# A change to a kernel

A Trainium2 kernel in raw Bass. Each change is traced through the code before it is run; then its result is given, and at the end why.

## The inputs

From the reference program:

~~~python
D_MODEL = 1024
BATCH = 1
SEQ = 256
DEPTH = 2
DEC_BATCH = 8
DEC_SEQ = 8
PAST_LEN = 2048
PAGE_SIZE = 128
N_META = 16
MIX_WIDTH = D_MODEL
POOL_WIDTH = MIX_WIDTH // 2
CONV_WIDTH = MIX_WIDTH - POOL_WIDTH
POOL_WINDOWS = (2, 4, 8, 16)
N_POOL_GROUPS = len(POOL_WINDOWS)
POOL_GROUP = POOL_WIDTH // N_POOL_GROUPS
POOL_BUF = max(POOL_WINDOWS) - 1
CONV_KERNEL = 31
CONV_BUF = CONV_KERNEL - 1
IN_COLS = POOL_WIDTH + 2 * CONV_WIDTH
D_FF = ((8 * D_MODEL // 3 + 255) // 256) * 256
N_EXPERTS = 8
TOP_K = 2
EXPERT_FF = 7 * D_MODEL // 2
N_DENSE = (DEPTH + 1) // 2
N_MOE = DEPTH // 2
RMS_EPS = 1e-6
LN_EPS = 1e-5
kernel_name = 'hybrid_pool_conformer_conv_decoder_step'
_drawn_inputs = setup_inputs
def setup_inputs(seed: int = 0) -> dict:
    key = jax.random.key(seed)
    ks = jax.random.split(key, 24)
    f32 = jnp.float32
    def nrm(k, shape, scale):
        return jax.random.normal(k, shape, f32) * scale
    return {
        'x_prompt': nrm(ks[0], (BATCH, SEQ, D_MODEL), 1.0),
        'x_sample': nrm(ks[1], (DEC_BATCH, DEC_SEQ, D_MODEL), 1.0),
        'state_pool': nrm(ks[2], (DEPTH, DEC_BATCH, POOL_BUF, POOL_WIDTH), 1.0),
        'state_conv': nrm(ks[3], (DEPTH, DEC_BATCH, CONV_BUF, CONV_WIDTH), 0.5),
        'meta_tokens': nrm(ks[4], (N_META, D_MODEL), 1.0),
        'norm1_g': 1.0 + nrm(ks[5], (DEPTH, D_MODEL), 0.02),
        'w_in': nrm(ks[6], (DEPTH, D_MODEL, IN_COLS), D_MODEL ** -0.5),
        'pool_w': nrm(ks[7], (DEPTH, N_POOL_GROUPS, POOL_GROUP, POOL_GROUP), POOL_GROUP ** -0.5),
        'pool_scale': 1.0 + nrm(ks[8], (DEPTH, POOL_WIDTH), 0.02),
        'conv_dw_w': nrm(ks[9], (DEPTH, CONV_KERNEL, CONV_WIDTH), CONV_KERNEL ** -0.5),
        'conv_dw_b': nrm(ks[10], (DEPTH, CONV_WIDTH), 0.02),
        'conv_ln_g': 1.0 + nrm(ks[11], (DEPTH, CONV_WIDTH), 0.02),
        'conv_ln_b': nrm(ks[12], (DEPTH, CONV_WIDTH), 0.02),
        'conv_pw_w': nrm(ks[13], (DEPTH, CONV_WIDTH, CONV_WIDTH), CONV_WIDTH ** -0.5),
        'w_out': nrm(ks[14], (DEPTH, MIX_WIDTH, D_MODEL), MIX_WIDTH ** -0.5),
        'norm2_g': 1.0 + nrm(ks[15], (DEPTH, D_MODEL), 0.02),
        'ffn_w_gate': nrm(ks[16], (N_DENSE, D_MODEL, D_FF), D_MODEL ** -0.5),
        'ffn_w_up': nrm(ks[17], (N_DENSE, D_MODEL, D_FF), D_MODEL ** -0.5),
        'ffn_w_down': nrm(ks[18], (N_DENSE, D_FF, D_MODEL), D_FF ** -0.5),
        'router_w': nrm(ks[19], (N_MOE, D_MODEL, N_EXPERTS), D_MODEL ** -0.5),
        'moe_w_gate': nrm(ks[20], (N_MOE, N_EXPERTS, D_MODEL, EXPERT_FF), D_MODEL ** -0.5),
        'moe_w_up': nrm(ks[21], (N_MOE, N_EXPERTS, D_MODEL, EXPERT_FF), D_MODEL ** -0.5),
        'moe_w_down': nrm(ks[22], (N_MOE, N_EXPERTS, EXPERT_FF, D_MODEL), EXPERT_FF ** -0.5),
        'final_norm_g': 1.0 + nrm(ks[23], (D_MODEL,), 0.02),
    }
def setup_inputs(seed=0):
    import zlib
    import numpy as np
    out = dict(_drawn_inputs(seed))
    spreads = {}
    factors = {}
    for name, (base, spread) in spreads.items():
        noise = np.random.default_rng([zlib.crc32(name.encode()), seed]).standard_normal(out[name].shape)
        drawn = base * np.exp(spread * noise) if base else spread * noise
        out[name] = jnp.asarray(drawn.astype(out[name].dtype))
    for name, factor in factors.items():
        out[name] = (out[name] * factor).astype(out[name].dtype)
    return out
~~~

## The kernel

This version passes the check below. Parts that the changes do not touch are left out, as marked.

~~~python
from contextlib import ExitStack
import concourse.bass as bass
from concourse import mybir
F32 = mybir.dt.float32
F32R = mybir.dt.float32r
I32 = mybir.dt.int32
U32 = mybir.dt.uint32
ALU = mybir.AluOpType
ACT = mybir.ActivationFunctionType
ds = bass.ds
P = 128
MM_BANKS = 6
# ... lines 13 to 16 left out
def hybrid_trunk(nc, x_prompt, x_sample, state_pool, state_conv, meta_tokens, norm1_g, w_in, pool_w,
# ... lines 18 to 20 left out
    D = x_prompt.shape[2]
    SEQ, META = x_prompt.shape[1], meta_tokens.shape[0]
    DB, DS = x_sample.shape[0], x_sample.shape[1]
# ... lines 24 to 30 left out
    EF = moe_w_gate.shape[3]
    KD = D // P
    TP = META + SEQ
    T = TP + DB * DS
    TT = T // 3
# ... lines 36 to 40 left out
    PSEG, CSEG = PB + TP, CB + TP
    PS1, CS1 = PB + DS, CB + DS
    PEXT, CEXT = PSEG + DB * PS1, CSEG + DB * CS1
# ... lines 44 to 61 left out
    NJ = EF // 512
    ES = 6 * NJ
    assert ES % RAW == 0
    NSEL = NE + 6
    def gate_slot(j):
        return 0 if j == 0 else 6 * j - 2
    def up_slot(j):
        return gate_slot(j) + 2
    def down_slot(j):
        return 6 * j + 8 if j < NJ - 1 else 6 * j + 4
# ... lines 72 to 93 left out
    with ExitStack() as ctx:
        def sem(name):
            return ctx.enter_context(nc.semaphore(name))
        def sb(name, shape, dt=F32, at=ctx):
            return at.enter_context(nc.sbuf_tensor(name, shape, dt))
# ... lines 99 to 102 left out
        ident = sb("ident", [P, P])
        ones = sb("ones", [P, P])
        before = sb("before", [P, P])
# ... lines 106 to 121 left out
        tap_hi = sb("tap_hi", [P, L * KC * TAPS], F32R, dense)
        tap_lo = sb("tap_lo", [P, L * KC * TAPS], F32, dense)
        x_hi = sb("x_hi", [P, KD, T], F32R, dense)
        x_lo = sb("x_lo", [P, KD, T], F32R, dense)
        rstd = sb("rstd", [P, T], F32, dense)
        scratch = sb("scratch", [P, 4, T], F32, dense)
        nrm_a, nrm_t = scratch[:, 0, :], scratch[:, 1, :]
        sqs, sq = scratch[:, 2, :], scratch[:, 3, :]
        mixer = ExitStack()
        m_hi = sb("m_hi", [P, KD, T], F32R, mixer)
        m_lo = sb("m_lo", [P, KD, T], F32R, mixer)
        pool_ext = sb("pool_ext", [P, NG, PEXT], F32, mixer)
        win_sum = sb("win_sum", [P, 2, PEXT], F32, mixer)
        conv_ext = sb("conv_ext", [P, KC, CEXT], F32, mixer)
        y = sb("y", [P, KC, T], F32, mixer)
        z = sb("z", [P, 4, T], F32, mixer)
        y_pool = sb("y_pool", [P, NG, T], F32, mixer)
        mixer.close()
        spread_in = scratch[0:TT, 0, :]
        e_hi = m_hi[:, KC:, :].rearrange("p k t -> p (k t)")[:, 0:3 * CSEG].rearrange("p (c t) -> p c t", c=3)
        e_lo = m_lo[:, KC:, :].rearrange("p k t -> p (k t)")[:, 0:3 * CSEG].rearrange("p (c t) -> p c t", c=3)
        ffn = ExitStack()
        f_hi = sb("f_hi", [P, NFT, T], F32R, ffn)
        f_lo = sb("f_lo", [P, NFT, T], F32R, ffn)
        gs, us = scratch[:, 0:2, :], scratch[:, 2:4, :]
        ffn.close()
        first = ExitStack()
        x_tok = sb("x_tok", [TT, 3, D], F32, first)
        par_rows = sb("par_rows", [64, P], F32, first)
        dw_rows = sb("dw_rows", [TAPS, L, CW], F32, first)
        first.close()
        dense.close()
# ... lines 154 to 160 stand in the diff
        xg_lo = sb("xg_lo", [P, KD, P], F32R, moe)
        act_s = sb("act_s", [P, 512], F32, moe)
        act_f = sb("act_f", [P, 512], F32, moe)
        ft_hi = sb("ft_hi", [P, 4, P], F32R, moe)
        ft_lo = sb("ft_lo", [P, 4, P], F32R, moe)
        o_hi = sb("o_hi", [P, D], F32R, moe)
        o_lo = sb("o_lo", [P, D], F32R, moe)
        sel = sb("sel", [TT, 3, P], F32R, moe)
        sel_t = sb("sel_t", [P, T], F32R, moe)
        slot_gate = sb("slot_gate", [P, 1], F32, moe)
        lg = sb("lg", [TT, 3, NE], F32, moe)
        top = sb("top", [TT, 3, 8], F32, moe)
        top_i = sb("top_i", [TT, 3, 8], U32, moe)
        top_f = sb("top_f", [TT, 3, 2], F32, moe)
        gt = sb("gt", [TT, 3, 4], F32, moe)
        hot1 = sb("hot1", [TT, 3, NE], F32, moe)
        hot2 = sb("hot2", [TT, 3, NE], F32, moe)
        hot = sb("hot", [TT, 3, NE], F32, moe)
        gates = sb("gates", [TT, 3, 2, NE], F32, moe)
        posm = sb("posm", [TT, 3, NE], F32, moe)
        posc = sb("posc", [TT, 3, 2, NE], F32, moe)
        POS = sb("POS", [TT, 3, NSEL], F32, moe)
        GT = sb("GT", [TT, 3, NSEL], F32, moe)
        cnt = sb("cnt", [P, NE], F32, moe)
        over = sb("over", [P, 2, NE], F32, moe)
        n_chunks = sb("n_chunks", [P, NE], F32, moe)
        key = sb("key", [P, 2, NE], F32, moe)
        pick = sb("pick", [P, 6, 2 * NE], F32, moe)
        prod = sb("prod", [P, 6, 2 * NE], F32, moe)
        key_sum = sb("key_sum", [P, 1], F32, moe)
        prod3 = sb("prod3", [TT, 3, 2 * NE], F32, moe)
        eids_f = sb("eids_f", [P, 8], F32, moe)
        table_load = sb("table_load", [1, 1], F32, moe)
        eids = sb("eids", [P, 8], I32, moe)
        ps = ctx.enter_context(nc.psum_tensor("ps", [P, 8, 512], F32))
        SUM_BANK, TOKEN_SUMS = ps[:, 6, 0:T], ps[0:TT, 7, 0:3]
        G_, U_, T_, X0, X1, X2 = (ps[:, i, :] for i in (0, 1, 2, 5, 6, 7))
        D_ = ps[:, 3:5, :]
        landed = [sem(f"landed{i}") for i in range(RAW)]
        hi_done, lo_done, w_used = sem("hi_done"), sem("lo_done"), sem("w_used")
        mm_done, evac = sem("mm_done"), sem("evac")
        consts = sem("consts")
        x_landed, par_landed, past_landed = sem("x_landed"), sem("par_landed"), sem("past_landed")
        x_hi_done, x_lo_done = sem("x_hi_done"), sem("x_lo_done")
        sq_ready, sums_done, sums_read = sem("sq_ready"), sem("sums_done"), sem("sums_read")
        ext_zero = sem("ext_zero")
        z_scaled, tanh_done, v_done = sem("z_scaled"), sem("tanh_done"), sem("v_done")
        pooled, pooled_hi, pooled_lo = sem("pooled"), sem("pooled_hi"), sem("pooled_lo")
        m_hi_done = sem("m_hi_done")
        e_hi_done, e_lo_done, y_ready = sem("e_hi_done"), sem("e_lo_done"), sem("y_ready")
        pool_lo_done = sem("pool_lo_done")
        tap_hi_done, tap_lo_done = sem("tap_hi_done"), sem("tap_lo_done")
        diag_hi_done, diag_lo_done, factors_done = sem("diag_hi_done"), sem("diag_lo_done"), sem("factors_done")
        ln_centred, ln_sq = sem("ln_centred"), sem("ln_sq")
        ln_scaled, ln_act, ln_lo = sem("ln_scaled"), sem("ln_act"), sem("ln_lo")
        sq_pair, sq_sum = sem("sq_pair"), sem("sq_sum")
        packed = sem("packed")
        rw_landed, conv_step = sem("rw_landed"), sem("conv_step")
        gate_scaled, silu_done = sem("gate_scaled"), sem("silu_done")
        f_ready, f_hi_done, f_lo_done = sem("f_ready"), sem("f_hi_done"), sem("f_lo_done")
        state_stored = sem("state_stored")
        gb_landed, hn_sq = sem("gb_landed"), sem("hn_sq")
        rwg_done, logits_done, hot_done, ranks_done = sem("rwg_done"), sem("logits_done"), sem("hot_done"), sem("ranks_done")
        gap_done, exp_done, hn_done, hn_hi_done, hn_lo_done = (sem(n) for n in ("gap_done", "exp_done", "hn_done", "hn_hi_done", "hn_lo_done"))
        tok_rstd = sem("tok_rstd")
        routed, extra_done = sem("routed"), sem("extra_done")
        top_done, route_step = sem("top_done"), sem("route_step")
        sel_ready, gather_done, xg_hi_done, xg_lo_done = (sem(n) for n in ("sel_ready", "gather_done", "xg_hi_done", "xg_lo_done"))
# ... lines 229 to 234 stand in the diff
        def h_group(i, k):
            return GROUP[[("x", k), ("wout", 0, k), ("down", k)][i]] + 1
        def token_pieces():
            out = []
            for name, start, n in (("meta", 0, META), ("prompt", META, SEQ), ("sample", TP, DB * DS)):
                at = start
                while at < start + n:
                    m = min(start + n, (at // TT + 1) * TT) - at
                    out.append((at // TT, at % TT, m, name, at - start))
                    at += m
            return out
        PIECES = token_pieces()
        SRC = {"meta": meta_tokens, "prompt": x_prompt[0], "sample": x_sample.rearrange("a b d -> (a b) d")}
        DST = {"prompt": y_prompt[0], "sample": y_sample.rearrange("a b d -> (a b) d")}
        def samples(ap):
            return ap.rearrange("p (b t) -> p b t", b=DB)
        def state_dsts(l):
            return [(pool_s[l].rearrange("b r d -> (b r) d"), DB * PB),
                    (conv_s[l, 0:HB].rearrange("b r d -> (b r) d"), DB * PB),
                    (conv_s[l, HB:DB].rearrange("b r d -> (b r) d"), DB * PB),
                    (pool_p[l, 0], PB), (conv_p[l, 0], CB)]
        SUMS = {name: i for i, name in enumerate(
            [("norm", 0), ("spread norm", 0), ("mean", 0), ("var", 0), ("spread var", 0), ("norm", 1),
             ("norm", 2), ("spread norm", 2), ("mean", 1), ("var", 1), ("spread var", 1)])}
        def raw_slot(i):
            return raw[:, i % RAW, :]
        def blk(w, k0, nk, c0, nc_):
            return w[k0 * P:(k0 + nk) * P, c0:c0 + nc_].rearrange("(k p) n -> p k n", p=P), nk, nc_
        def dense_slots():
            out = []
            for l in range(L):
                out += [blk(w_in[l], 0, KD, 256 * s, 256) for s in WIN_ORDER[:5]]
# ... lines 267 to 271 left out
                if l == 0:
# ... lines 273 to 275 left out
                    for c, parts in enumerate(DOWN_PARTS):
# ... lines 277 to 326 left out
        for j in range(NJ):
            PASS_USED[gate_slot(j) + 1] = (g_done, NJ, j + 1)
            PASS_USED[up_slot(j) + 1] = (u_done, NJ, j + 1)
        PASS_USED[down_slot(NJ - 1) + 1] = (d_done, 1, 2)
# ... lines 331 to 344 left out
        def split_hi_dense(act, n):
            r, hi, lo = parts(n, slot_size(n))
            if is_diag(n):
# ... lines 348 to 354 left out
                for j in range(taps):
                    at = (l * KC + c) * TAPS + a + j
                    nc.scalar.activation(lo[:, j * P:(j + 1) * P], ident[:], ACT.Copy, scale=tap_lo[:, at:at + 1]
# ... lines 358 to 362 left out
            nc.scalar.activation(hi, r, ACT.Copy).then_inc(hi_done, 1)
# ... lines 364 to 373 left out
        def split_hi_pass(act, p, i):
# ... lines 375 to 378 left out
            nc.scalar.activation(hi, r, ACT.Copy).then_inc(hi_done, 1)
# ... lines 380 to 385 left out
        def _(sp):
# ... lines 387 to 390 left out
            for n, (src, nk, ncol) in enumerate(SLOTS):
# ... lines 392 to 396 left out
                sp.dma_start(dst, src).then_inc(landed[n % RAW], 16)
            def load_expert(p, e):
                for j in range(NJ):
                    todo = [(gate_slot(j) + i, moe_w_gate, i, j) for i in (0, 1)]
                    todo += [(up_slot(j) + i, moe_w_up, i, j) for i in (0, 1)]
                    for jj in ([j - 1] if j else []) + ([j] if j == NJ - 1 else []):
                        todo += [(down_slot(jj) + i, moe_w_down, i, jj) for i in (0, 1)]
                    for i, w, half, jj in todo:
# ... lines 405 to 407 left out
                        if w is moe_w_down:
                            src = we[:, (4 * jj + 2 * half) * P:(4 * jj + 2 * half + 2) * P, :]
                            src = src.rearrange("a (k p) n -> p (a k) n", p=P)
                            dst = raw_slot(n).rearrange("p (k n) -> p k n", k=2)
                        else:
                            src = we[:, 4 * half * P:4 * (half + 1) * P, 512 * jj:512 * (jj + 1)]
                            src = src.rearrange("a (k p) n -> p (a k) n", p=P)
                            dst = raw_slot(n).rearrange("p (k n) -> p k n", k=4)
                        sp.dma_start(dst, src).then_inc(landed[n % RAW], 16)
# ... lines 417 to 434 left out
        def _(pool):
# ... lines 436 to 440 left out
            link(nc.gpsimd.memset(ident[:], 0.0))
            link(nc.gpsimd.affine_select(out=ident[:], in_=ident[:], compare_op=ALU.not_equal, fill=1.0,
# ... lines 443 to 465 left out
            def diagonals(l, k):
# ... lines 467 to 472 left out
                nc.gpsimd.tensor_tensor(
                    w_hi[:, n % SPLIT, 0:taps * P].rearrange("p (k n) -> p k n", k=taps),
                    ident[:].unsqueeze(1).broadcast_to([P, taps, P]),
                    tap_hi[:, at:at + taps].bitcast(F32).unsqueeze(2).broadcast_to([P, taps, P]), ALU.mult
                ).then_inc(diag_hi_done, 1)
            def mixer_layer(l):
# ... lines 479 to 494 left out
                for g in POOL_ORDER:
# ... lines 496 to 501 left out
                    src, shift = pool_ext[:, g, :], 1
                    for s in range(g + 1):
                        dst = win_sum[:, s % 2, :]
                        lo = 2 * shift - 1
                        link(nc.gpsimd.tensor_tensor(dst[:, lo:PEXT], src[:, lo:PEXT],
                                                     src[:, lo - shift:PEXT - shift], ALU.add))
                        src, shift = dst, 2 * shift
                    mean, win = win_sum[:, (g + 1) % 2, :], WINDOWS[g]
                    link(nc.gpsimd.tensor_scalar(mean[:, PB:PEXT], src[:, PB:PEXT], 1.0 / win, 0.0,
                                                 ALU.mult, ALU.add))
                    link(nc.gpsimd.tensor_tensor(mean[:, PB:PB + win - 1], src[:, PB:PB + win - 1],
# ... lines 513 to 528 left out
                else:
                    pool.wait_ge(mm_done, GROUP[("pool", 1, POOL_ORDER[-1])] + 1)
                    for i, g in enumerate((norm2_g[1:2, :], final_norm_g.rearrange("(a d) -> a d", a=1))):
                        pool.dma_start(gb[:, i, :], g.broadcast_to([TT, D])
# ... lines 533 to 535 left out
                    for t in range(3):
                        pool.wait_ge(hn_sq, 6)
                        nc.gpsimd.tensor_tensor(hn[:, t, :], yt[:, t, :], gb[:, 0, :], ALU.mult).then_inc(hn_done, 1)
                for i, (dst, rows) in enumerate(state_dsts(l)):
# ... lines 540 to 550 left out
            pool.wait_ge(routed, 1)
# ... lines 552 to 573 left out
            for i in range(6):
                for src, dst in ((posc, POS), (gates, GT)):
                    for t in range(3):
                        link(nc.gpsimd.tensor_tensor(prod3[:, t, :], src[:, t].rearrange("p c e -> p (c e)"),
# ... lines 578 to 593 left out
        def split_hi_gu(act, i, s):
# ... lines 595 to 597 left out
            nc.scalar.activation(hi, r, ACT.Copy).then_inc(hi_done, 1)
# ... lines 599 to 603 left out
        def _(act):
# ... lines 605 to 612 left out
            def x_hi_parts(i, l, which, ks=range(KD)):
                for k in ks:
# ... lines 615 to 617 left out
                    nc.scalar.activation(x_hi[:, k, :], h[:, k, :], ACT.Copy, scale=col(l, which, k)
                                         ).then_inc(x_hi_done, 1)
            def mixer_layer(l):
                b = MIX_BASE[l]
                if l == 0:
                    x_hi_parts(0, 0, NG1)
                    nc.scalar.activation(tap_hi[:], params[:, 64:], ACT.Copy).then_inc(tap_hi_done, 1)
                split_to(b + 2)
                for half in (0, 1):
                    split_to(b + (S_DIAG if half else 3))
                    for i in (0, 1):
                        c = 2 * half + i
# ... lines 630 to 633 left out
                    for q, c in enumerate(PE_TILES):
                        if c // 2 == half:
                            act.wait_ge(v_done, 8 * l + 2 * c + 1)
                            nc.scalar.activation(e_hi[:, q, :], conv_ext[:, c, 0:CSEG], ACT.Copy
                                                 ).then_inc(e_hi_done, 1)
                def pooled_high(g):
                    q = POOL_ORDER.index(g)
                    act.wait_ge(pooled, NG * l + q + 1)
                    nc.scalar.activation(pooled_at(g)[0], y_pool[:, g, :], ACT.Copy).then_inc(pooled_hi, 1)
                def m_high(name, k, scale):
                    act.wait_ge(mm_done, GROUP[name] + 1)
                    nc.scalar.activation(m_hi[:, k, :], ps[:, GROUP[name] % MM_BANKS, 0:T], ACT.Copy, scale=scale
# ... lines 646 to 654 left out
                for c in range(KC):
# ... lines 656 to 662 left out
                    nc.scalar.activation(x_hi[:, c, :], z[:, c, :], ACT.Copy).then_inc(ln_act, 1)
# ... lines 664 to 679 left out
            def gate_up(i, uu, split):
# ... lines 681 to 686 left out
                for x in (0, 1):
                    act.wait_ge(f_ready, u * 2 + (x + 1))
                    nc.scalar.activation(f_hi[:, ds(u * 2 + x, 1), :], us[:, x:x + 1, :], ACT.Copy
                                         ).then_inc(f_hi_done, 1)
            with act.Fori(0, LOOPS) as i:
                for uu in range(3):
                    gate_up(i, uu, lambda s, i=i: split_hi_gu(act, i, s))
            split_at[0] = FFN_BASE + 6 * LOOPS + 2
            for uu in range(FU - 3 * LOOPS):
                gate_up(LOOPS, uu, lambda s: split_to(FFN_BASE + 6 * LOOPS + s))
            n = DOWN_BASE
            for c, ks in enumerate(DOWN_PARTS):
                for _ in ks:
                    split_to(n + 2)
                    n += 1
                x_hi_parts(2, 1, NG1, (2 * c, 2 * c + 1))
            mixer_layer(1)
            def token_squares(tiles, ready, done):
                for t, i in tiles:
                    ready(t, i)
                    q = 3 * i + t
                    nc.scalar.activation(hn[:, q // 2, 512 * (q % 2):512 * (q % 2 + 1)], yt[:, t, 512 * i:512 * (i + 1)],
                                         ACT.Square, accum_out=nt[0:TT, t, 2 + i:3 + i]).then_inc(done, 1)
            token_squares([(t, i) for i in (0, 1) for t in range(3)],
                          lambda t, i: act.wait_ge(evac, GROUP[("htok", t, i)] + 1), hn_sq)
            act.wait_ge(evac, GROUP[("state", 1, 0)])
            for i, (_, rows) in enumerate(state_dsts(1)):
                q = GROUP[("state", 1, i)]
                act.wait_ge(mm_done, q + 1)
                nc.scalar.activation(state_io[0:rows, i, :], ps[0:rows, q % MM_BANKS, :], ACT.Copy).then_inc(evac, 1)
            act.wait_ge(tok_rstd, 1)
            for t in range(3):
                act.wait_ge(hn_done, t + 1)
                nc.scalar.activation(hn_hi[:, t, :], hn[:, t, :], ACT.Copy, scale=nt[0:TT, t, 1:2]).then_inc(hn_hi_done, 1)
# ... lines 721 to 730 stand in the diff
                act.wait_ge(comb_read, p * 6 + 1)
                for i in (0, 1):
                    nc.scalar.activation(o_hi[:, 512 * i:512 * (i + 1)], D_[:, i, :], ACT.Copy, scale=slot_gate[:, 0:1]
                                         ).then_inc(o_hi_done, 1)
            def expert_pass(p):
                def after(i):
                    for j in range(NJ):
                        c = p * NJ + j
                        if i == gate_slot(j) + 1:
                            act.wait_ge(g_done, c + 1)
                            act.wait_ge(e_f, c + 1)
                            nc.scalar.activation(act_s[:], G_, ACT.Silu).then_inc(e_silu, 1)
                        if i == (up_slot(0) + 1 if j == 0 else down_slot(j - 1) + 1):
                            act.wait_ge(t_done, c + 2)
                            nc.scalar.activation(ft_hi[:], T_.rearrange("p (k s) -> p k s", k=4), ACT.Copy
# ... lines 746 to 751 stand in the diff
                    if i == 0:
# ... lines 753 to 758 stand in the diff
            n_over = act.value_load(eids[0:1, 6:7], min_val=0, max_val=5)
            with act.If(n_over > 0):
                with act.Fori(0, n_over) as i:
                    expert_pass(i + NE)
                act.nop()
            n_pass = n_over + NE
            out_hi(n_pass)
            token_squares([(t, i) for t in range(3) for i in (0, 1)],
                          lambda t, i: act.wait_ge(comb_read, n_pass * 6 + (2 * t + i + 2)), fin_sq)
        @block.vector
        def _(dve):
            split_to, split_at = splitter(dve, split_lo_dense)
            step = [0]
            def link(ins):
                step[0] += 1
                ins.then_inc(dve_step, 1)
                dve.wait_ge(dve_step, step[0])
            def bank(name):
                return ps[:, GROUP[name] % MM_BANKS, :]
            def made(name):
                dve.wait_ge(mm_done, GROUP[name] + 1)
            def rsqrt(a, yy, tt):
                link(nc.vector.tensor_scalar(yy.bitcast(I32), a.bitcast(I32), 1, None, ALU.logical_shift_right))
                link(nc.vector.tensor_scalar(yy.bitcast(I32), yy.bitcast(I32), -1.0, RSQRT_SEED, ALU.mult, ALU.add))
                for _ in range(3):
                    link(nc.vector.tensor_tensor(tt, yy, yy, ALU.mult))
                    link(nc.vector.scalar_tensor_tensor(tt, tt, -0.5, a, ALU.mult, ALU.mult))
                    link(nc.vector.scalar_tensor_tensor(yy, tt, 1.5, yy, ALU.add, ALU.mult))
            def rstd_from_sum(name, n, eps):
                dve.wait_ge(sums_done, SUMS[name] + 1)
                link(nc.vector.tensor_scalar(nrm_a, SUM_BANK, 1.0 / n, eps, ALU.mult, ALU.add))
                dve.sem_inc(sums_read, 1)
                rsqrt(nrm_a, rstd[:], nrm_t)
            def rstd_by_token(name, n, eps):
# ... lines 793 to 796 left out
                nc.vector.tensor_tensor(spread_in.rearrange("p (t n) -> p t n", t=3),
                                        ident[0:TT, 0:TT].unsqueeze(1).broadcast_to([TT, 3, TT]),
# ... lines 799 to 814 left out
            def mixer_layer(l):
                b = MIX_BASE[l]
                def conv(chains, taps):
                    for j in taps:
                        for c, pr in chains:
                            if pr:
                                src, dst = conv_ext[:, c, j:j + TP], y[:, c, 0:TP]
                            else:
                                src = samples(conv_ext[:, c, CSEG:CEXT])[:, :, j:j + DS]
                                dst = samples(y[:, c, TP:T])
                            if j == (PE_TAPS[-1] if pr and c == PE_TILES[-1] else 0):
                                ins = nc.vector.tensor_scalar(dst, src, tap(l, c, j), col(l, DWB, c), ALU.mult, ALU.add)
                            else:
                                dve.wait_ge(conv_step, conv_n[0] - len(chains) + 1)
                                ins = nc.vector.scalar_tensor_tensor(dst, src, tap(l, c, j), dst, ALU.mult, ALU.add)
# ... lines 830 to 844 left out
                rstd_by_token(("norm", 2 * l), D, 1e-6)
# ... lines 846 to 849 left out
                for half in (0, 1):
                    s0 = 2 * half
                    split_to(b + s0 + 2)
                    if half:
# ... lines 854 to 860 left out
                    if half:
# ... lines 862 to 868 left out
                    if half == 0:
# ... lines 870 to 881 left out
                    for i in (0, 1):
                        c = 2 * half + i
# ... lines 884 to 889 left out
                    dve.wait_ge(v_done, 8 * l + 4 * (half + 1))
                    dve.wait_ge(evac, GROUP[("past_conv", l, 1)] + 1)
                    for q, c in enumerate(PE_TILES):
                        if c // 2 == half:
# ... lines 894 to 926 left out
                def m_low(name, k, scale=None):
                    dve.wait_ge(m_hi_done, KD * l + M_ORDER.index(k) + 1)
                    src, hi = bank(name)[:, 0:T], m_hi[:, k, :].bitcast(F32)
                    ins = (nc.vector.tensor_tensor(m_lo[:, k, :], src, hi, ALU.subtract) if scale is None else
                           nc.vector.scalar_tensor_tensor(m_lo[:, k, :], src, scale, hi, ALU.mult, ALU.subtract))
# ... lines 932 to 991 left out
                if l == 0:
                    for i, (_, rows) in enumerate(state_dsts(0)):
# ... lines 994 to 998 left out
            rstd_from_sum(("norm", 1), D, 1e-6)
# ... lines 1000 to 1027 left out
            for c, ks in enumerate(DOWN_PARTS):
# ... lines 1029 to 1040 left out
            def rstd_tokens():
                link(nc.vector.tensor_tensor(nt[0:TT, :, 3], nt[0:TT, :, 3], nt[0:TT, :, 2], ALU.add))
                link(nc.vector.tensor_scalar(nt[0:TT, :, 0], nt[0:TT, :, 3], 1.0 / D, 1e-6, ALU.mult, ALU.add))
# ... lines 1044 to 1070 left out
            def hn_low(t):
                dve.wait_ge(hn_hi_done, t + 1)
                nc.vector.scalar_tensor_tensor(hn_lo[:, t, :], hn[:, t, :], nt[0:TT, t, 1:2], hn_hi[:, t, :].bitcast(F32),
                                               ALU.mult, ALU.subtract).then_inc(hn_lo_done, 1)
            hn_low(0)
            hn_low(1)
            dve.wait_ge(ranks_done, 1)
            link(nc.vector.scalar_tensor_tensor(posm[:].rearrange("p t e -> p (t e)"), ps[0:TT, 7, 0:3 * NE], 1.0,
                                                hot[:].rearrange("p t e -> p (t e)"), ALU.add, ALU.mult))
            link(nc.vector.tensor_scalar(posm[:], posm[:], -1.0, None, ALU.add))
            link(nc.vector.tensor_copy(POS[:, :, 0:NE], posm[:]))
            def select(p):
                for t in range(3):
                    nc.vector.tensor_scalar(sel[:, t, :], iota_slot[0:TT, :], POS[:, t, ds(p, 1)], None, ALU.is_equal
                                            ).then_inc(sel_ready, 1)
            select(0)
            hn_low(2)
            dve.wait_ge(evac, N_GROUPS)
            nc.vector.memset(sel_t[:].bitcast(F32), 0.0).then_inc(route_step, 1)
            nc.vector.memset(slot_gate[:], 0.0).then_inc(route_step, 1)
            nc.vector.memset(D_, 0.0).then_inc(route_step, 1)
            dve.wait_ge(exp_done, 1)
            link(nc.vector.tensor_scalar(gt[:, :, 2], gt[:, :, 1], 1.0, None, ALU.add))
            link(nc.vector.reciprocal(gt[:, :, 2], gt[:, :, 2]))
            link(nc.vector.tensor_tensor(gt[:, :, 3], gt[:, :, 1], gt[:, :, 2], ALU.mult))
            link(nc.vector.tensor_tensor(gates[:, :, 0, :], hot1[:], over_experts(gt[:, :, 2]), ALU.mult))
            link(nc.vector.tensor_tensor(gates[:, :, 1, :], hot2[:], over_experts(gt[:, :, 3]), ALU.mult))
            link(nc.vector.tensor_tensor(gates[:, :, 0, :], gates[:, :, 0, :], gates[:, :, 1, :], ALU.add))
            nc.vector.tensor_copy(gates[:, :, 1, :], gates[:, :, 0, :]).then_inc(route_step, 1)
            nc.vector.tensor_copy(GT[:, :, 0:NE], gates[:, :, 0, :]).then_inc(route_step, 1)
            nc.vector.tensor_copy(cnt[:], ps[:, 7, 3 * NE:4 * NE]).then_inc(route_step, 1)
            dve.wait_ge(route_step, 6)
            dve.sem_inc(routed, 1)
            dve.sem_inc(selt_read, 2)
            dve.sem_inc(d_done, 1)
# ... lines 1106 to 1112 stand in the diff
            def out_lo(p):
                for i in (0, 1):
                    dve.wait_ge(o_hi_done, p * 2 + (i + 1))
                    cols = slice(512 * i, 512 * (i + 1))
                    nc.vector.scalar_tensor_tensor(o_lo[:, cols], D_[:, i, :], slot_gate[:, 0:1],
                                                   o_hi[:, cols].bitcast(F32), ALU.mult, ALU.subtract).then_inc(o_lo_done, 1)
            def add_outputs(p, parts_):
                for i in parts_:
                    t, half = divmod(i, 2)
                    dve.wait_ge(comb_done, p * 6 + (i + 1))
                    cols = yt[:, t, 512 * half:512 * (half + 1)]
                    nc.vector.tensor_tensor(cols, cols, (X0, X1, X2)[i % 3][0:TT, :], ALU.add).then_inc(comb_read, 1)
            def hidden(c):
                dve.wait_ge(u_done, c + 1)
                dve.wait_ge(e_silu, c + 2)
                dve.wait_ge(t_done, c + 1)
                nc.vector.tensor_tensor(act_f[:], act_s[:], U_, ALU.mult).then_inc(e_f, 1)
            def expert_pass(p):
                def after(i):
                    for j in range(NJ):
                        c = p * NJ + j
                        if i == up_slot(j) + 1 and j:
                            hidden(c)
                        if i == (up_slot(0) + 1 if j == 0 else down_slot(j - 1) + 1):
                            dve.wait_ge(ft_hi_done, c + 1)
                            nc.vector.tensor_tensor(ft_lo[:], T_.rearrange("p (k s) -> p k s", k=4),
                                                    ft_hi[:].bitcast(F32), ALU.subtract).then_inc(ft_lo_done, 1)
                    if i == 0:
                        out_lo(p)
                    for q in range(3):
                        if i == up_slot(0) + 1 + q:
                            add_outputs(p, [q])
                        if i == down_slot(0) + 1 + q:
                            add_outputs(p, [3 + q])
                    if i == gate_slot(4) + 1:
                        dve.wait_ge(selt_done, p + 1)
                        nc.vector.tensor_copy(sel_t[:], X0[:, 0:T]).then_inc(selt_read, 1)
                        nc.vector.tensor_copy(slot_gate[:], X1[:, 0:1]).then_inc(selt_read, 1)
                    if i == gate_slot(4) + 1:
                        dve.wait_ge(extra_done, 1)
                        select(p + 1)
                for i in range(ES):
                    if i == up_slot(0) + 3:
                        hidden(p * NJ)
# ... lines 1157 to 1177 left out
        def _(pe):
# ... lines 1179 to 1193 left out
            def sums(name, rhs, ready, count):
# ... lines 1195 to 1197 left out
                for c, x in enumerate(rhs):
# ... lines 1199 to 1215 left out
            for k in range(KD):
                out = group(("x", k))
                for t in range(3):
                    ins = nc.tensor.transpose(out[:, TT * t:TT * (t + 1)], x_tok[:, t, P * k:P * (k + 1)], ident[0:TT, 0:TT])
# ... lines 1220 to 1222 left out
            nc.tensor.transpose(out[:, 0:64], par_rows[:], ident[0:64, 0:64])
            for l in range(L):
                for c in range(KC):
                    o = 64 + (l * KC + c) * TAPS
                    ins = nc.tensor.transpose(out[:, o:o + TAPS], dw_rows[:, l, P * c:P * (c + 1)], ident[0:TAPS, 0:TAPS])
# ... lines 1228 to 1241 left out
            def mixer_layer(l):
# ... lines 1243 to 1256 left out
                for g in range(NG):
                    ins = nc.tensor.transpose(out[:, n_rows * g:n_rows * (g + 1)], state_io[:, 0, P * g:P * (g + 1)],
                                              ident[0:n_rows, 0:n_rows])
                ins.then_inc(mm_done, 1)
                for i in (0, 1):
                    out = group(("past_conv", l, i))
                    for c in (0, 1):
                        for hb in (0, 1):
                            at = n_rows * (2 * c + hb)
                            ins = nc.tensor.transpose(out[:, at:at + n_rows],
                                                      state_io[:, 1 + hb, P * (2 * i + c):P * (2 * i + c + 1)],
                                                      ident[0:n_rows, 0:n_rows])
# ... lines 1269 to 1275 left out
                for q, c in enumerate(PE_TILES):
                    out = group(("conv", l, c))
                    pe.wait_ge(e_lo_done, len(PE_TILES) * l + q + 1)
                    for k, (first, end) in enumerate(DIAG_PARTS[q]):
# ... lines 1280 to 1322 left out
                for s in range(4):
# ... lines 1324 to 1338 left out
                    if l == 1 and m in HALF_DONE:
# ... lines 1340 to 1342 left out
                        for t in range(3):
                            out = group(("htok", t, i))
                            for k in range(4):
                                ins = nc.tensor.transpose(out[0:TT, P * k:P * (k + 1)],
                                                          h[:, 4 * i + k, TT * t:TT * (t + 1)], ident[:])
# ... lines 1348 to 1357 left out
                for i, (_, rows) in enumerate(state_dsts(l)):
                    out = group(("state", l, i))
                    for g in range(NG):
                        ins = nc.tensor.transpose(out[0:rows, P * g:P * (g + 1)], srcs[i](g), ident[:])
# ... lines 1362 to 1375 left out
                                      k == 0, k == KD - 1)
                        ins.then_inc(mm_done, 1)
            with pe.Fori(0, LOOPS) as i:
                for uu in range(3):
                    gate_up(i, uu)
            for uu in range(FU - 3 * LOOPS):
                gate_up(LOOPS, uu)
            n = DOWN_BASE
            for c, ks in enumerate(DOWN_PARTS):
                outs = [group(("down", 2 * c + i)) for i in (0, 1)]
                k0 = 0
                for part, nk in enumerate(ks):
                    split_ready(n)
                    hi, lo = dense_slot(n, 256)
                    pe.wait_ge(f_lo_done, min(k0 + nk, NFT))
                    for i in (0, 1):
                        for k in range(nk):
                            cols = slice(P * i, P * (i + 1))
                            ins = mm3(outs[i][:, 0:T], hi[:, k, cols], lo[:, k, cols], f_hi[:, k0 + k, :], f_lo[:, k0 + k, :],
                                      k0 + k == 0, k0 + k == NFT - 1)
                        if part == len(ks) - 1:
                            ins.then_inc(mm_done, 1)
                    if part < len(ks) - 1:
                        ins.then_inc(w_used, 1)
                    k0 += nk
                    n += 1
            mixer_layer(1)
            pe.wait_ge(hot_done, 1)
            for t in range(3):
                for u in range(t + 1):
                    nc.tensor.matmul(ps[0:TT, 7, NE * t:NE * (t + 1)], (before if u == t else ones)[0:TT, 0:TT],
                                     hot[:, u, :], start=(u == 0), stop=(u == t))
# ... lines 1408 to 1422 stand in the diff
                for i in outputs:
                    t, half = divmod(i, 2)
                    pe.wait_ge(comb_read, p * 6 + max(i - 1, 1))
                    for o in (o_hi, o_lo):
                        ins = nc.tensor.matmul((X0, X1, X2)[i % 3][0:TT, :], sel_t[:, TT * t:TT * (t + 1)],
                                               o[:, 512 * half:512 * (half + 1)], start=(o is o_hi), stop=(o is o_lo))
                    ins.then_inc(comb_done, 1)
            def expert_pass(p):
                def hidden(j, slot0, out, done):
                    for half in (0, 1):
                        i = slot0 + half
                        pe.wait_ge(lo_done, p * ES + (MOE_BASE + i + 1))
                        _, hi, lo = (x.rearrange("p (k n) -> p k n", k=4) for x in parts(MOE_BASE + i))
                        for k in range(4):
                            kk = 4 * half + k
                            ins = mm3(out, xg_hi[:, kk, :], xg_lo[:, kk, :], hi[:, k, :], lo[:, k, :], kk == 0, kk == 7)
                        ins.then_inc(done if half else w_used, 1)
                def down(j):
                    pe.wait_ge(ft_lo_done, p * NJ + (j + 2))
                    if j == 0:
                        pe.wait_ge(o_lo_done, p * 2 + 2)
                    for half in (0, 1):
                        i = down_slot(j) + half
                        pe.wait_ge(lo_done, p * ES + (MOE_BASE + i + 1))
                        _, hi, lo = (x.rearrange("p (k n) -> p k n", k=2) for x in parts(MOE_BASE + i))
                        for k in range(2):
                            for d in (0, 1):
                                cols = slice(512 * d, 512 * (d + 1))
                                kk = 2 * half + k
                                ins = mm3(D_[:, d, :], ft_hi[:, kk, :], ft_lo[:, kk, :], hi[:, k, cols], lo[:, k, cols],
                                          j == 0 and kk == 0, j == NJ - 1 and kk == 3)
                        ins.then_inc(d_done if j == NJ - 1 and half else w_used, 1)
                pe.wait_ge(xg_lo_done, p * 2 + 2)
                for j in range(NJ):
                    c = p * NJ + j
                    pe.wait_ge(e_silu, c + 1)
                    hidden(j, gate_slot(j), G_, g_done)
                    pe.wait_ge(e_f, c + 1)
                    hidden(j, up_slot(j), U_, u_done)
                    if j:
                        down(j - 1)
                    if j < 2:
                        combine(p, range(3 * j, 3 * j + 3))
                    pe.wait_ge(e_f, c + 2)
                    pe.wait_ge(ft_lo_done, c + 1)
                    for k in range(4):
                        ins = nc.tensor.transpose(T_[:, P * k:P * (k + 1)], act_f[:, P * k:P * (k + 1)], ident[:])
                    ins.then_inc(t_done, 1)
                    if j == 3:
                        pe.wait_ge(comb_read, p * 6 + 7)
                        for t in range(3):
                            nc.tensor.transpose(X0[:, TT * t:TT * (t + 1)], sel[:, t, :].bitcast(F32), ident[0:TT, 0:TT])
                        for t in range(3):
# ... lines 1476 to 1488 stand in the diff
            n_over = pe.value_load(eids[0:1, 6:7], min_val=0, max_val=5)
            with pe.If(n_over > 0):
                with pe.Fori(0, n_over) as i:
                    expert_pass(i + NE)
                pe.nop()
            combine(n_over + NE, range(6))
_INS = ['x_prompt', 'x_sample', 'state_pool', 'state_conv', 'meta_tokens', 'norm1_g', 'w_in', 'pool_w', 'pool_scale',
        'conv_dw_w', 'conv_dw_b', 'conv_ln_g', 'conv_ln_b', 'conv_pw_w', 'w_out', 'norm2_g', 'ffn_w_gate', 'ffn_w_up',
        'ffn_w_down', 'router_w', 'moe_w_gate', 'moe_w_up', 'moe_w_down', 'final_norm_g']
def kernel(**inputs):
    import numpy as _np
    import concourse.bacc as _bacc
    from concourse import mybir as _mybir
    from concourse.bass_utils import run_bass_kernel_spmd as _run
    nc = _bacc.Bacc("TRN2", target_bir_lowering=False, num_devices=1)
    arrays, args = {}, []
    for name in _INS:
        a = _np.ascontiguousarray(inputs[name])
        arrays[f"in_{name}_dram"] = a
        args.append(nc.dram_tensor(f"in_{name}_dram", a.shape, _mybir.dt.from_np(a.dtype), kind="ExternalInput").ap())
    layers, prompts = inputs["w_in"].shape[0], inputs["x_prompt"].shape[0]
    pool_state, conv_state = inputs["state_pool"].shape, inputs["state_conv"].shape
    outs = [inputs["x_prompt"].shape, inputs["x_sample"].shape,
            (layers, prompts) + tuple(pool_state[2:]), (layers, prompts) + tuple(conv_state[2:]),
            pool_state, conv_state]
    for i, shape in enumerate(outs):
        args.append(nc.dram_tensor(f"out_{i}_dram", tuple(shape), _mybir.dt.float32, kind="ExternalOutput").ap())
    hybrid_trunk(nc, *args)
    r = _run(nc, [arrays], core_ids=[0])
    return tuple(r.results[0][f"out_{i}_dram"] for i in range(len(outs)))
~~~

## The check

Each version is built for the chip and then run in the instruction-level simulator with its race detector on. The run must end, and the outputs must be finite and agree with the reference within bounds. A version can fail by a data race, a semaphore race, a deadlock, NaN or inf, wrong values, a read of memory that it has not written, or a refusal by the build. The simulator fills memory that was never written with NaN and refuses most reads of bytes that still belong to an earlier tile.

## Change 1, to the kernel above

~~~diff
--- before.py
+++ after.py
@@ -154,7 +154,8 @@
         moe = ctx
         gb = sb("gb", [TT, 2, D], F32, moe)
         yt = sb("yt", [TT, 3, D], F32, moe)
-        hn = sb("hn", [TT, 3, D], F32, moe)
+        hn_all = sb("hn", [P, 3, D], F32, moe)
+        hn, xs = hn_all[0:TT], hn_all[:, 0, :]
         hn_hi = sb("hn_hi", [TT, 3, D], F32R, moe)
         hn_lo = sb("hn_lo", [TT, 3, D], F32R, moe)
         xg_hi = sb("xg_hi", [P, KD, P], F32R, moe)
@@ -229,6 +230,7 @@
         g_done, u_done, e_silu, e_f, t_done, ft_hi_done, ft_lo_done, d_done = (
             sem(n) for n in ("g_done", "u_done", "e_silu", "e_f", "t_done", "ft_hi_done", "ft_lo_done", "d_done"))
         o_hi_done, o_lo_done, comb_done, comb_read = (sem(n) for n in ("o_hi_done", "o_lo_done", "comb_done", "comb_read"))
+        xs_done, x_turned = sem("xs_done"), sem("x_turned")
         selt_done, selt_read = sem("selt_done"), sem("selt_read")
         fin_sq, fin_out, stored = sem("fin_sq"), sem("fin_out"), sem("stored")
         dve_step, act_step, pool_step = sem("dve_step"), sem("act_step"), sem("pool_step")
@@ -721,10 +723,14 @@
             act.wait_ge(gap_done, 1)
             nc.scalar.activation(gt[:, :, 1], gt[:, :, 0], ACT.Exp).then_inc(exp_done, 1)
             def gathered_hi(p):
+                act.wait_ge(x_turned, p * 2 + 2)
+                for i, x in enumerate((X2, X0)):
+                    nc.scalar.activation(xg_hi[:, 4 * i:4 * i + 4, :], x.rearrange("p (k s) -> p k s", k=4), ACT.Copy
+                                         ).then_inc(xg_hi_done, 1)
+            def rows_copy(p):
                 act.wait_ge(gather_done, p * 2 + 2)
                 for i, x in enumerate((X0, X1)):
-                    nc.scalar.activation(xg_hi[:, 4 * i:4 * i + 4, :], x.rearrange("p (k s) -> p k s", k=4), ACT.Copy
-                                         ).then_inc(xg_hi_done, 1)
+                    nc.scalar.activation(xs[:, 512 * i:512 * (i + 1)], x, ACT.Copy).then_inc(xs_done, 1)
             def out_hi(p):
                 act.wait_ge(d_done, p + 1)
                 act.wait_ge(selt_read, p * 2 + 2)
@@ -746,6 +752,8 @@
                                                  ).then_inc(ft_hi_done, 1)
                     if i == 0:
                         out_hi(p)
+                    if i == gate_slot(NJ - 1):
+                        rows_copy(p + 1)
                 nc.scalar.activation(table_load[:], ones[0:1, 0:1], ACT.Silu)
                 for i in range(ES):
                     split_hi_pass(act, p, i)
@@ -753,6 +761,7 @@
                         gathered_hi(p)
                     else:
                         after(i - 2)
+            rows_copy(0)
             with act.Fori(0, NE) as p:
                 expert_pass(p)
             act.wait_ge(extra_done, 1)
@@ -1106,7 +1115,7 @@
             for s in (e_silu, e_f, t_done, ft_lo_done, comb_read):
                 dve.sem_inc(s, 1)
             def gathered_lo(p):
-                for i, x in enumerate((X0, X1)):
+                for i, x in enumerate((X2, X0)):
                     dve.wait_ge(xg_hi_done, p * 2 + (i + 1))
                     nc.vector.tensor_tensor(xg_lo[:, 4 * i:4 * i + 4, :], x.rearrange("p (k s) -> p k s", k=4),
                                             xg_hi[:, 4 * i:4 * i + 4, :].bitcast(F32), ALU.subtract).then_inc(xg_lo_done, 1)
@@ -1408,15 +1417,21 @@
             for u in range(3):
                 ins = nc.tensor.matmul(ps[:, 7, 3 * NE:4 * NE], ones[0:TT, :], hot[:, u, :], start=(u == 0), stop=(u == 2))
             ins.then_inc(ranks_done, 1)
-            def gather(p, half):
+            def gather(p):
                 pe.wait_ge(sel_ready, p * 3 + 3)
-                for m in range(4 * half, 4 * half + 4):
+                for half, out in enumerate((X0, X1)):
                     for t in range(3):
                         for src in (hn_hi, hn_lo):
-                            ins = nc.tensor.matmul((X0, X1)[half][:, P * (m % 4):P * (m % 4 + 1)],
-                                                   src[:, t, P * m:P * (m + 1)], sel[:, t, :],
+                            ins = nc.tensor.matmul(out, sel[:, t, :], src[:, t, 512 * half:512 * (half + 1)],
                                                    start=(t == 0 and src is hn_hi), stop=(t == 2 and src is hn_lo))
-                ins.then_inc(gather_done, 1)
+                    ins.then_inc(gather_done, 1)
+            def turn_rows(p):
+                pe.wait_ge(xs_done, p * 2 + 2)
+                for half, out in enumerate((X2, X0)):
+                    for k in range(4):
+                        m = 4 * half + k
+                        ins = nc.tensor.transpose(out[:, P * k:P * (k + 1)], xs[:, P * m:P * (m + 1)], ident[:])
+                    ins.then_inc(x_turned, 1)
             def combine(p, outputs):
                 pe.wait_ge(o_lo_done, p * 2 + 2)
                 pe.wait_ge(selt_read, p * 2 + 2)
@@ -1476,13 +1491,15 @@
                             ins = nc.tensor.matmul(X1[:, 0:1], sel[:, t, :].bitcast(F32), GT[:, t, ds(p, 1)],
                                                    start=(t == 0), stop=(t == 2))
                         ins.then_inc(selt_done, 1)
-                    if j >= NJ - 2:
+                    if j == NJ - 2:
                         pe.wait_ge(selt_read, p * 2 + 4)
-                        gather(p + 1, j - (NJ - 2))
+                        gather(p + 1)
+                turn_rows(p + 1)
                 down(NJ - 1)
             pe.wait_ge(hn_lo_done, 3)
-            gather(0, 0)
-            gather(0, 1)
+            gather(0)
+            pe.wait_ge(routed, 1)
+            turn_rows(0)
             with pe.Fori(0, NE) as p:
                 expert_pass(p)
             pe.wait_ge(extra_done, 1)
~~~

### Trace

1. Hunks in order.
- Allocation: `hn` [TT,3,D] becomes `hn_all` [P,3,D]. `hn` is its rows 0:TT, and `xs` is block 0 on all 128 rows.
- Semaphores: `xs_done` and `x_turned` are added.
- ACT: `gathered_hi` waits on `x_turned` and reads X2, X0. The new `rows_copy` waits on `gather_done` and writes X0, X1 into `xs`.
- ACT `after`: `rows_copy(p + 1)` at `gate_slot(NJ - 1)`.
- ACT: `rows_copy(0)` before the pass loop.
- DVE: `gathered_lo` reads X2, X0.
- PE: `gather(p)` writes both halves with `sel` stationary; the new `turn_rows` transposes `xs` into X2, X0.
- PE: one `gather(p + 1)` at j == NJ-2, `turn_rows(p + 1)` before `down(NJ - 1)`, and a prologue with a `routed` wait.

2. Shapes and space. T = 16+256+64 = 336, TT = 112, EF = 3584, NJ = 7, ES = 42. A row of `hn` stays at 3*1024*4 = 12288 bytes, and fewer partitions already reserved those bytes on all 128, so space does not grow. The partial index `hn_all[0:TT]` has the same form as `src[:, t]`, used on `posc`.

3. Arithmetic of the gather. `sel[:, t, :]` is [112,128] and stationary; `src[:, t, 512*half:...]` is [112,512] and moving; both are F32R. The output is [128 slots, 512 features], 2 KiB, one bank. Each half is one group of six matmuls: start at t=0 with `hn_hi`, stop at t=2 with `hn_lo`. By the Trainium skill's matmul page (`lhsT.T @ rhs`), row s holds token features for slot s. All 128 rows are written, zero where no token matches.

4. Arithmetic of the turn. Transposing `xs[:, P*m:P*(m+1)]` puts features of block m on partitions and slots in columns. X2 holds m = 0..3 and X0 holds 4..7. `gathered_hi` and `gathered_lo` both pair X2 with `xg[0:4]` and X0 with `xg[4:8]`. The operands are fp32 `xs` and fp32 `ident`, as for `act_f` into `T_`. The values match the old [feature, slot] layout.

5. Does `rows_copy(0)` overwrite live `hn`? ACT waits `gather_done` >= 2. PE reaches that only after `pe.wait_ge(hn_lo_done, 3)`, and each `hn_low(t)` waits `hn_hi_done` t+1, which itself follows `hn_done`. So Pool's writes, ACT's reads and DVE's reads of `hn` are all complete.

6. Rows 112..127 of `xs` lay under dense tensors. The dense work of PE precedes the gather in program order, DVE's precedes `hn_low`, and Pool's mixer precedes `hn_done`. The copy of 128 rows is the first access under the new name, and `turn_rows` waits `xs_done` 2 before reading. Their exact addresses are not printed; the chain covers the compute users visible.

7. Prologue banks. X2 is bank 7, which holds the ranks and counts. The reads are the `posm` instruction and `nc.vector.tensor_copy(cnt[:], ps[:, 7, ...])`. The latter is one of six `route_step` increments, and `routed` follows `dve.wait_ge(route_step, 6)`. `pe.wait_ge(routed, 1)` therefore precedes the first write to X2. X0 is rewritten only after `xs_done` 2, when ACT has read X0 and X1.

8. Prologue deadlock? DVE reaches `routed` after `exp_done`; ACT issues the Exp before `rows_copy(0)`. ACT then waits for `gather(0)`, which needs `sel_ready` 3 and `hn_lo_done` 3, both issued by DVE before the `exp_done` wait. PE waits for `routed` only after issuing the gather. No cycle.

9. First pass, p = 0. ACT at i = 0 waits `x_turned` 2, copies X2 then X0, with one `xg_hi_done` each. DVE reads X2 after count 1 and X0 after count 2, so the two engines never read one bank together. PE starts after `xg_lo_done` 2. Its combine later writes X0, X1 and X2: X0 and X2 were read by then, and X1 by `rows_copy`, covered by `xs_done`.

10. Late part of a pass. Slots: gate(5) = 28,29; up(5) = 30,31; down(4) = 32,33; gate(6) = 34,35. `after(i - 2)` reaches 34 at loop i = 36. Could ACT's stall there starve PE? `gather(p + 1)` sits at the end of j = 5 and needs weight slots up to 33. ACT has split 0..36 by then. It also needs `e_f` from `hidden` at 31, whose Silu is at `after(29)`. At i = 35, `after(33)` has already waited for the j = 5 transposes; only the gather remains. `selt_read` and `sel_ready` come from DVE at `gate_slot(4) + 1` = 23. Closed without a cycle.

11. `gather(p + 1)` now writes X1 one j earlier. The last reader of X1 is the `slot_gate` copy, counted in `selt_read`: 2 initially plus 2 per pass, so `p * 2 + 4` covers both copies of pass p. `sel` holds p+1, since `sel_ready` must reach 3(p+1)+3, and it stays until the next pass's `select`.

12. `turn_rows(p + 1)` before `down(6)`. The wait is `xs_done` 2(p+1)+2; for p = 0 that is 4, from the copies before the loop and at i = 36. X2's last user is add_outputs 5; PE at j == 3 waited `comb_read` 6p+7, which counts the initial 1 and all six adds. ACT's wait at i = 41 needs t_done of j = 6, issued before `turn_rows`. `down(6)` afterwards still gets its `ft_lo_done`.

13. `xg_hi` and `xg_lo` reuse. Pass p+1 writes them after `x_turned`, which PE raises after every `hidden` of pass p. The Trainium skill's TensorE page states that matmuls start and complete in program order, so those reads are done. `xs` reuse: `rows_copy(p + 1)` waits on a gather that follows `turn_rows(p)` on PE.

14. Last trip, p = 7, and with overflow p = 7+n_over. `rows_copy(p + 1)` and `turn_rows(p + 1)` still run, and the overflow loop starts with `gathered_hi(8)` matched at `x_turned` 18. Without overflow nobody reads the turned rows; the final `combine` overwrites X0 and X2 on PE itself, and X1 follows `xs_done`. Does `token_squares` overwrite `xs` under a PE read? Its first wait is `comb_read` n_pass*6+2, needing an add after a final combine matmul, which follows the transposes on PE.

15. Semaphore increments. `xs_done` has only ACT as source, `x_turned` only PE, and `gather_done` still gets two per pass from PE. Each wait is on a full pair, so no different increment can meet it.

16. Weighing. No data, order, value or build fault was found. The riskiest new access is the X2 write of `turn_rows(0)` over the counts; `pe.wait_ge(routed, 1)` closes it. Next is the `xs` alias of `hn`, closed by `pe.wait_ge(hn_lo_done, 3)` and at the end by `comb_read`. The forecast is that the version passes, with residual doubt about omitted lines.

Verdict before the run: it passes the check (chance of passing: 88 in 100).

### Result

The version passed the check. It also gave the right result on a Trainium2 chip.

## Why change 1 passed

A near version failed with a data race:

~~~text
PsumBankConflict: PSUM bank conflict (core 0): PE WRITE(ps) and the earlier DVE READ(ps) both use PSUM bank 7, partitions 0-31, and nothing orders them: the earlier instruction is DVE instruction #765 and engine PE is only synchronized with DVE instructions through #753.
Prior Instruction I-4399 : DVE TensorCopy out=[dt.float32@cnt_set:[[8, 128], [1, 8]]] in=[dt.float32@ps_set+3608:[[4096, 128], [1, 8]]]  update:S[route_step]++1
[cut]
~~~

From that version to this one:

~~~diff
--- before.py
+++ after.py
@@ -1499,4 +1499,5 @@
             pe.wait_ge(hn_lo_done, 3)
             gather(0)
+            pe.wait_ge(routed, 1)
             turn_rows(0)
             with pe.Fori(0, NE) as p:
~~~

The place that could most easily have broken is the first write of `turn_rows(0)`. It transposes into X2, which is `ps[:, 7, :]`. DVE still reads that bank late in routing: `nc.vector.tensor_copy(cnt[:], ps[:, 7, 3 * NE:4 * NE])`.

`xs_done` gives no order here. `gather(0)` needs `sel_ready` 3 and `hn_lo_done` 3, both raised before the `cnt` copy, and ACT's `rows_copy(0)` needs only that gather.

The near version lacks `pe.wait_ge(routed, 1)`, the only line that differs. Its message names the pair: a PE write to bank 7 and the DVE TensorCopy into `cnt_set`, #765, with PE synchronised only through #753. The read offset 3608 is 7*512 + 24, so bank 7, column `3 * NE`.

In this version that copy is one of the six `route_step` increments DVE waits for before `dve.sem_inc(routed, 1)`, so PE cannot write early.

Before change 1, gather wrote only X0 and X1. After the rank and count matmuls, X2's bank was next written by `combine`, behind `pe.wait_ge(selt_read, p * 2 + 2)`, and DVE raises that initial 2 after the same wait.

The rule, from the message and the Trainium skill's PSUM page, is that two engines' accesses to one bank and quadrant must be ordered. The near version on a chip: not run.

The trace in hindsight. Step 7 decided it: it names the `cnt` read in bank 7 and the `routed` wait, the very pair in the near version's message. The recount agrees: six `route_step` increments, slots 28 to 36, `x_turned` 18 for `gathered_hi(8)`, `comb_read` 6p+7. Step 6 rests on left-out lines, as it says of the addresses under rows 112 to 127. The simulator pass settles that doubt, and the ordering doubts of steps 8 to 14, for the simulated run; the right result on the chip is separate evidence.

To carry over. When a change makes an engine write a PSUM bank earlier than before, list every other engine's last access to that whole bank, other columns included, and find the wait that covers each of them.
